# A change to a kernel

A Trainium2 kernel in raw Bass. Each change is traced through the code before it is run; then its result is given, and at the end why.

## The inputs

From the reference program:

~~~python
D_MODEL = 1024
BATCH = 1
SEQ = 256
DEPTH = 2
N_A = DEPTH // 2
N_B = DEPTH - N_A
PLE_DIM = 256
EPS = 1e-6
NEG = -1e30
BIG = 1e30
RET_HEADS = D_MODEL // 256
RET_QK_DIM = D_MODEL // RET_HEADS
RET_V_DIM = 2 * RET_QK_DIM
RET_QK_W = RET_HEADS * RET_QK_DIM
RET_V_W = RET_HEADS * RET_V_DIM
RET_CHUNK = 128
ROPE_BASE = 10000.0
NSA_DK = 128
NSA_DV = 128
NSA_W = 2 * D_MODEL
NSA_HEADS = NSA_W // NSA_DV
NSA_GROUPS = 4
NSA_HPG = NSA_HEADS // NSA_GROUPS
NSA_KV_W = NSA_GROUPS * NSA_DK
CMP_LEN = 32
CMP_STRIDE = 16
CMP_HIDDEN = 256
SEL_BLOCK = 64
N_SEL = 16
WIN = 512
Q_BLOCK = 128
DEPTH_2 = 1
CHUNK = 128
A_GROUPS = 8
A_GROUP_DIM = D_MODEL // A_GROUPS
A_WIDTH = A_GROUPS * A_GROUP_DIM
B_HEADS = 8
B_QK_DIM = 64
B_V_DIM = 2 * B_QK_DIM
B_QK_WIDTH = B_HEADS * 2 * B_QK_DIM
B_WIDTH = B_HEADS * B_V_DIM
ROPE_THETA = 10000.0
LN_EPS = 1e-5
RMS_EPS = 1e-5
DEEPNORM_ALPHA = (2 * DEPTH_2) ** 0.25
DEEPNORM_BETA = (8 * DEPTH_2) ** -0.25
IN_WIDTH = sum(IN_SIZES)
def setup_inputs(seed=0):
    out = dict(first_inputs(seed))
    for name, value in second_inputs(seed + 1).items():
        if name != "x":
            out[name + "_2"] = value
    return out
def setup_inputs(seed=0):
    import zlib
    import numpy as np
    out = dict(_drawn_inputs(seed))
    spreads = {}
    factors = {'ret_norm': 3.101,
     'ret_gn': 6.519,
     'kv_norm': 8.0,
     'cmp_pe_k': 8.0,
     'cmp_pe_v': 26.574,
     'nsa_norm': 8.0,
     'ple_norm': 24.772,
     'final_norm': 3.001,
     'a_ln_g_2': 8.0,
     'a_ln_b_2': 45.459,
     'a_b_s_2': 8.0,
     'b_lam_q1_2': 3.611,
     'b_lam_k1_2': 8.0,
     'b_lam_q2_2': 64.0,
     'b_lam_k2_2': 64.0,
     'b_subln_g_2': 31.88}
    for name, (base, spread) in spreads.items():
        noise = np.random.default_rng([zlib.crc32(name.encode()), seed]).standard_normal(out[name].shape)
        drawn = base * np.exp(spread * noise) if base else spread * noise
        out[name] = __import__('jax').numpy.asarray(drawn.astype(out[name].dtype))
    for name, factor in factors.items():
        out[name] = (out[name] * factor).astype(out[name].dtype)
    return out
~~~

## The kernel

This version passes the check below. Parts that the changes do not touch are left out, as marked.

~~~python
from contextlib import ExitStack
import numpy as np
import concourse.bass as bass
from concourse import mybir
F32 = mybir.dt.float32
F32R = mybir.dt.float32r
I32 = mybir.dt.int32
ALU = mybir.AluOpType
ACT = mybir.ActivationFunctionType
AX_X = mybir.AxisListType.X
P = 128
D = 1024
T = 256
MT = T // P
KD = D // P
PLE = 256
EPS = 1e-6
NEG = -1e30
RH, RQK, RV = 4, 256, 512
NH, NG, HPG, DK = 16, 4, 4, 128
NSA_W = NH * DK
CMP_LEN, CMP_STRIDE, CMP_HID = 32, 16, 256
NCMP = (T - CMP_LEN) // CMP_STRIDE + 1
NBLK = NG * NCMP
SECOND = 64
CMP_ROWS = SECOND + NBLK
NSA_SCALE = float(DK) ** -0.5
BH, BQK, BV = 8, 64, 128
B_SCALE = float(BQK) ** -0.5
AG = 8
EPS2 = 1e-5
LAM_INIT = 0.2
ALPHA = float(2 ** 0.25)
RAW_SLOTS = 3
SPLIT_SLOTS = 4
AHEAD = 3
CH = 2048
MISC = 4
HALF = 512
# ... lines 40 to 69 left out
CONST_ORDER = ["ident", "causal", "upper", "cmp_mask", "cmp_any", "cmp_sum", "inv_freq"]
RET_CONST_ORDER = ["cos", "sin", "decay"]
COLUMNS = {"ret": KD, "ple0": KD, "kv": KD, "nsa": KD, "ple1": KD, "fin": KD, "ret_gn": RH * RV // P,
           "sub_ln": 1, "pe_k": CMP_LEN, "pe_v": CMP_LEN}
class Plan:
    def __init__(self):
        self.sched = []
        self.chunks = []
        self.chunk_of = {}
        self.chunk_no = {}
        self.block_no = {}
        self.misc_no = {}
        self.upto = {}
        self.uses = 0
        self.used_up = {}
        self.done_at = {}
        self.blocks = {}
    def block(self, name, chunks, orient, xt):
        self.blocks[name] = dict(chunks=chunks, orient=orient, xt=xt)
        for chunk in chunks:
            self.chunk_of[chunk[0]] = chunk
    def run(self, name, parts=None):
        b = self.blocks[name]
        n = len(b["chunks"])
        for i in (range(n) if parts is None else parts):
            key = b["chunks"][i][0]
            if key not in self.chunk_no:
# ... lines 97 to 106 left out
        self.upto[name] = len(self.chunks)
        self.done_at[name] = self.uses
    def tile(self, name, m, kh=None):
        for key, _, ks, *_ in self.blocks[name]["chunks"]:
            if kh is not None and ks[0] // 4 != kh:
                continue
            if m == 0:
                self.chunk_no[key] = len(self.chunks)
                self.chunks.append(self.chunk_of[key])
            else:
                self.uses += 1
                self.used_up[self.chunk_no[key]] = self.uses
        self.block_no.setdefault(name, len(self.block_no))
        self.sched.append(("tile", name, m, kh))
        self.upto[name] = len(self.chunks)
        self.done_at[name] = self.uses
    def misc(self, *name):
        self.misc_no[name] = len(self.misc_no)
        self.sched.append(("misc", name))
        self.upto[name] = len(self.chunks)
def weight_blocks(plan, w):
    def std(name, src, col, ktiles, orient, xt, k0=0, kper=4):
        ch = []
        for c in range(ktiles // kper):
            rows = src[(k0 + c * kper) * P:(k0 + (c + 1) * kper) * P, col:col + HALF]
            ch.append(((name, c), rows.rearrange("(k p) n -> p k n", p=P), range(c * kper, (c + 1) * kper),
                       HALF, 0, HALF, True))
        plan.block(name, ch, orient, xt)
# ... lines 135 to 139 left out
    for h in range(RH):
        std(f"ret_v{h}", rw, 2 * D + h * HALF, KD, "nat", "A", kper=4 if h else 2)
        std(f"ret_g{h}", rw, 4 * D + h * HALF, KD, "tr", "A")
    for n, src in enumerate([w["ple_w_emb"][0], w["ple_w_emb"][1], w["w_ple_2"][0]]):
# ... lines 144 to 150 left out
    for i, part in enumerate(["kc", "vc", "ks", "vs", "kw", "vw"]):
        std(part, w["kv_w"], i * HALF, KD, "nat" if part in ("vs", "vw") else "tr", "B")
    for kv in "kv":
        src = w[f"cmp_w1_{kv}"]
# ... lines 155 to 172 left out
def tensor_order(plan):
    r, m = plan.run, plan.misc
    def norm(n, block, filler=None):
        if filler:
            plan.tile(filler, 0)
        m("norm", n, 0, 0)
        m("norm", n, 0, 1)
        if filler:
            plan.tile(filler, 1)
        plan.tile(block, 0, 0)
        m("norm", n, 1, 0)
        m("norm", n, 1, 1)
        plan.tile(block, 0, 1)
        plan.tile(block, 1, 0)
        plan.tile(block, 1, 1)
# ... lines 188 to 204 left out
    r("ret_out0", [2])
    r("ret_out1", [0])
    r("ret_out0", [3])
    r("ret_out1", [1, 2, 3])
    r("emb0_0")
    norm("ple0", "ple0_0", "emb0_1")
# ... lines 211 to 227 left out
    for g in range(NG):
        fill = [(f"nsa_g{g}", 0), (f"nsa_g{g}", 1)]
        fill += [(f"nsa_q{g + 1}", 0), (f"nsa_q{g + 1}", 1)] if g + 1 < NG else [("nsa_out0", 0), ("nsa_out0", 1)]
        for hd in range(HPG):
            m("S", g, 0, hd)
# ... lines 233 to 245 left out
    r("nsa_out0", [2])
    r("nsa_out1", [0, 1, 2])
    r("nsa_out0", [3])
    r("nsa_out1", [3])
    norm("ple1", "ple1_0", "emb2_0")
    r("ple1_1")
    norm("fin", "ple2_0", "emb2_1")
# ... lines 253 to 271 left out
    def take():
        n, c = fill.pop(0)
        r(n, [c])
# ... lines 275 to 298 left out
def xt_order():
# ... lines 300 to 305 left out
    for g in range(NG):
        o += [("PV", g, 0), ("PV", g, 1)]
    o += [("norm", "ple1", m, k) for m in range(MT) for k in range(2)]
    o += [("norm", "fin", m, k) for m in range(MT) for k in range(2)]
    o += [("sa", j) for j in range(4)]
# ... lines 311 to 313 left out
def xt_needed(name, i, j):
    half = min(i, 1)
    two = 2 * half + j // 2
    pairs = {"ret_q": "ret", "ret_k": "ret", "ret_v": "ret", "ret_g": "ret", "ple0_": "ple0", "ple1_": "ple1",
             "nsa_q": "nsa", "nsa_g": "nsa"}
    for k, n in pairs.items():
# ... lines 320 to 340 left out
def build(nc, w, consts, ret_consts, out):
    plan = Plan()
# ... lines 343 to 345 left out
    with ExitStack() as ctx:
        def sb(name, shape, dt=F32):
            return ctx.enter_context(nc.sbuf_tensor(name, shape, dt))
        def sem(name):
            return ctx.enter_context(nc.semaphore(name))
# ... lines 351 to 379 left out
        def carve(name, n, shape=None, start=None):
            a = here[0] if start is None else start
            here[0] = a + n
            assert here[0] <= 15232, (name, here[0])
            regions[name] = a
            ap = arena[:, a:a + n]
            return ap if shape is None else ap.rearrange(shape[0], **shape[1])
        def k3(name, n, a, start=None):
            return carve(name, n, ("p (a b) -> p a b", dict(a=a)), start)
# ... lines 389 to 424 left out
        PT = k3("PT", 5 * 512, 5)
# ... lines 426 to 430 left out
        KINDS = {"s0": 0, "s1": 1, "w0": 2, "w1": 3, "c": 4}
# ... lines 432 to 496 left out
        acc = [[ctx.enter_context(nc.psum_tensor(f"acc{p}{m}", [P, HALF], F32)) for m in range(2)] for p in range(2)]
        mps = [ctx.enter_context(nc.psum_tensor(f"misc{i}", [P, HALF], F32)) for i in range(MISC)]
        def bank(*name):
            return mps[plan.misc_no[name] % MISC]
        def misc_wait(eng, *name):
            i = plan.misc_no[name]
            eng.wait_ge(misc_full[i % MISC], i // MISC + 1)
        def pair(name):
            return acc[plan.block_no[name] % 2]
        def block_wait(eng, name):
            eng.wait_ge(chunk_used, plan.done_at[name])
        nat_no = {n: i for i, n in enumerate(n for n in plan.block_no if plan.blocks[n]["orient"] == "nat")}
        def tile_wait(eng, name, m):
            if m == 0:
                eng.wait_ge(first_tile, nat_no[name] + 1)
            else:
                block_wait(eng, name)
        block_names, misc_names = list(plan.block_no), list(plan.misc_no)
        freed, roots_done = {}, {}
        def signal(semaphore):
            count = [0]
            def on(ins):
                count[0] += 1
                ins.then_inc(semaphore, 1)
                return semaphore, count[0]
            return on
        xn_of = {"ret": xn, "ple0": xn, "kv": xn_kv, "ple1": xn, "fin": xn}
        NORMS = list(xn_of)
        def scores_of(hd, mp, qt):
            at_ = mp * P if qt == 0 else 2 * P + mp * T
            return pd[hd % 2][:, at_:at_ + (qt + 1) * P]
        block = ctx.enter_context(nc.Block())
        broadcast = {"fin": (w["final_norm"].unsqueeze(0), 0), "a_g": (w["a_ln_g_2"], 1), "a_b": (w["a_ln_b_2"], 0),
                     "ln_g": (w["ln_g_2"], 1), "ln_b": (w["ln_b_2"], 0)}
        def cmp_x(half):
            return (xhi, xlo)[half]["A"][:].rearrange("p k t -> p (k t)").rearrange("p (l c) -> p l c", c=P)
# ... lines 533 to 554 left out
            def rsqrt(src, dst, n):
                pool.wait_ge(pow_asked, pows[0] + 1)
                nc.gpsimd.tensor_tensor(dst, src, neg_half[:, 0:n], ALU.pow).then_inc(pow_done, 1)
                pows[0] += 1
            def load_gain(n):
                src, slot = broadcast[n]
                pool.dma_start(gain[slot], src.to_broadcast([P, D])).then_inc(gain_in[slot], 16)
            def load_p(n):
                if n:
                    pool.wait_ge(xt_done, xt_no[("p", n - 1)] + 1)
                pool.dma_start(p_in[:], w["p_T"][n]).then_inc(p_sem, 16)
# ... lines 566 to 595 left out
            load_gain("fin")
            load_gain("a_g")
            pool.wait_ge(h_final, MT)
            load_gain("a_b")
            rsqrt(ms[:], rstd[:], MT)
            for i in range(2):
                pool.wait_ge(zt_done, i + 1)
                pool.wait_ge(ua_done, 2)
                u = ua[:, 4 * i:4 * i + 4]
                nc.gpsimd.tensor_tensor(u, u, zt[i], ALU.mult).then_inc(uz_done, 1)
            pool.wait_ge(va_done, 2)
            load_gain("ln_g")
            load_gain("ln_b")
            for j in range(BH // 2):
                rsqrt(ms4, rs4, 4)
            for m in range(MT):
                rsqrt(ms[:, m:m + 1], rstd[:, m:m + 1], 1)
                if m == 0:
                    roots_done["out"] = pows[0]
                    pool.wait_ge(gain_in[0], 48)
                pool.wait_ge(scaled, m + 1)
                piece = h[:, 0, m * HALF:m * HALF + HALF]
                nc.gpsimd.tensor_tensor(piece, piece, gain[0][:, m * HALF:m * HALF + HALF], ALU.add)\
                    .then_inc(out_ready[0], 1)
        @block.scalar
        def _(act):
            done = [0]
            xts = [0]
            def split_until(n):
                while done[0] < min(n, len(plan.chunks)):
                    c = done[0]
                    key, _, ks, width, *_ = plan.chunks[c]
                    size = len(ks) * width
                    act.wait_ge(raw_in[c % RAW_SLOTS], 16 * (c // RAW_SLOTS + 1))
                    if c >= SPLIT_SLOTS:
                        act.wait_ge(chunk_used, plan.used_up[c - SPLIT_SLOTS])
                    nc.scalar.activation(whi[c % SPLIT_SLOTS][:, 0:size], raw[c % RAW_SLOTS][:, 0:size],
                                         ACT.Copy).then_inc(hi_done, 1)
                    done[0] += 1
            def before_misc(*name, ahead=AHEAD):
                split_until(plan.upto[name] + ahead)
                misc_wait(act, *name)
            def before_block(name):
                split_until(plan.upto[name] + AHEAD)
                block_wait(act, name)
            def hi_of(dst, src):
                nc.scalar.activation(dst, src, ACT.Copy).then_inc(xt_hi, 1)
                xts[0] += 1
            ssq_on, ssq_last = signal(ssq_done), []
            def square(m, nb, piece=None):
                if piece is not None:
                    act.wait_ge(h_piece, piece)
                if ssq_last:
                    act.wait_ge(*ssq_last.pop())
                ssq_last.append(ssq_on(nc.scalar.activation(
                    junk[:, 0:HALF], h[:, m, nb * HALF:nb * HALF + HALF], ACT.Square, scale=float(D) ** -0.5,
                    accum_out=ssq[:, m, nb:nb + 1])))
            def squares(first, nb):
                for m in range(MT):
                    square(m, nb, first + nb * MT + m + 1)
            def norm_hi(n, s):
                for m in range(MT):
                    for kh in range(2):
                        before_misc("norm", n, m, kh, ahead=0 if n == "ret" else 1 + m)
                        norm_hi_part(n, n, s, m, kh)
                        if n == "ret":
                            split_until(2 * m + kh + 1)
            def norm_hi_part(n, g, s, m, kh):
                for k in range(4 * kh, 4 * kh + 4):
                    ins = nc.scalar.activation(xhi[s][:, k, m * P:m * P + P],
                                               bank("norm", n, m, kh)[:, (k % 4) * P:(k % 4) * P + P],
                                               ACT.Copy, scale=cv[g][:, k:k + 1])
                ins.then_inc(xt_hi, 1)
                xts[0] += 1
            def p_hi(n):
                act.wait_ge(p_sem, 16 * (n + 1))
                if n:
                    block_wait(act, f"emb{n - 1}_1")
                hi_of(phi[:], p_in[:])
            junk = arena[:, 8704:8704 + HALF]
            v_on, sg_on, emb_on, sig_on = signal(v_done), signal(sg_done), signal(emb_done), signal(sig_done)
            for m in range(MT):
                act.wait_ge(x_in[m], 16)
                for nb in range(2):
                    square(m, nb)
            act.wait_ge(const_in, 16)
            norm_hi("ret", "A")
            p_hi(0)
            def y_hi(hd):
                for j in range(2):
                    act.wait_ge(y_done, 2 * hd + j + 1)
                    k = 4 * hd + 2 * j
                    hi_of(xhi["BC"[k // KD]][:, k % KD:k % KD + 2, :],
                          ytmp[j].rearrange("p (k t) -> p k t", k=2))
            for hd in range(RH):
                before_block(f"ret_v{hd}")
                if hd >= 2:
                    misc_wait(act, "o", hd - 2, 1)
                for m in range(MT):
                    ins = nc.scalar.activation(ret_v[hd % 2][:, m], pair(f"ret_v{hd}")[m][:], ACT.Copy)
                freed[f"ret_v{hd}"] = v_on(ins)
                if hd:
                    split_until(plan.upto[("onT", hd - 1, 1)] + AHEAD)
                    y_hi(hd - 1)
                before_block(f"ret_g{hd}")
                for j in range(2):
                    ins = nc.scalar.activation(sgT[hd % 2][:, j * HALF:j * HALF + HALF],
                                               pair(f"ret_g{hd}")[j][:], ACT.Silu)
                freed[f"ret_g{hd}"] = sg_on(ins)
            split_until(plan.upto[("onT", RH - 1, 1)] + AHEAD)
            y_hi(RH - 1)
            def emb_copy(n, i):
                before_block(f"emb{n}_{i}")
                for m in range(MT):
                    ins = nc.scalar.activation(embs[n][:, m, i * HALF:i * HALF + HALF],
                                               pair(f"emb{n}_{i}")[m][:], ACT.Copy)
                freed[f"emb{n}_{i}"] = emb_on(ins)
            def ple_gate(n):
                for i in range(2):
                    name = f"ple{n}_{i}"
                    split_until(plan.upto[name] + AHEAD)
                    for m in range(MT):
                        tile_wait(act, name, m)
                        freed[name] = sig_on(nc.scalar.activation(sig[i][:, m], pair(name)[m][:], ACT.Sigmoid))
                    if i == 0 and n < 2:
                        squares(8 * n + 4, 0)
            split_until(plan.upto["ret_out1"] + AHEAD)
            squares(0, 0)
            squares(0, 1)
            emb_copy(0, 0)
            norm_hi("ple0", "A")
            emb_copy(0, 1)
            p_hi(1)
            ple_gate(0)
            def copy_block(name, dsts, on):
                before_block(name)
                for m in range(2):
                    src = pair(name)[m][:]
                    if len(dsts[m].shape) == 3:
                        src = src.rearrange("p (a t) -> p a t", a=dsts[m].shape[1])
                    ins = nc.scalar.activation(dsts[m], src, ACT.Copy)
                freed[name] = on(ins)
            def sparse_attention():
                kv_on, hid_on, hidT_on, cmp_on, bg_on, q_on, gg_on, ex_on, pt_on = (
                    signal(kv_done), signal(hid_done), signal(hidT_done), signal(cmp_done), signal(bg_done), signal(q_done),
                    signal(gg_done), signal(ex_done), signal(pt_done))
                def hidden(kv):
                    before_block("cmp_" + kv)
                    act.wait_ge(hid_zero, 1)
                    for r in (0, SECOND):
                        ins = nc.scalar.activation(hid[r:r + NBLK], pair("cmp_" + kv)[0][r:r + NBLK, 0:CMP_HID],
                                                   ACT.Copy)
                    freed["cmp_" + kv] = hid_on(ins)
                def hidden_T(i):
                    before_misc("hidT", i)
                    freed[("hidT", i)] = hidT_on(nc.scalar.activation(
                        hidT[:, 0:2 * NBLK], bank("hidT", i)[:, 0:2 * NBLK], ACT.Gelu_apprx_tanh))
                def cmp_hi(i):
                    b = blk[i].rearrange("p (l c) -> p l c", c=NBLK)
                    for half in range(2):
                        ins = nc.scalar.activation(cmp_x(half)[:, :, 0:NBLK], b[:, 16 * half:16 * half + 16], ACT.Copy)
                    ins.then_inc(xt_hi, 1)
                    xts[0] += 1
                def queries(g):
                    copy_block(f"nsa_q{g}", [qTg[g % 2][:, 2 * b:2 * b + 2] for b in range(2)], q_on)
                squares(4, 1)
                emb_copy(1, 0)
                norm_hi("kv", "B")
                emb_copy(1, 1)
                copy_block("vs", [vsw[0][:, m] for m in range(MT)], kv_on)
                split_until(plan.upto["kc"] + AHEAD)
                act.wait_ge(blk_done, 1)
                cmp_hi(0)
                copy_block("ks", [ksw[:, 2 * b:2 * b + 2, 0:T] for b in range(2)], kv_on)
                hidden("k")
                act.wait_ge(blk_done, 2)
                cmp_hi(1)
                for kh in range(2):
                    norm_hi_part("kv", "nsa", "C", 0, kh)
                copy_block("kw", [ksw[:, 2 * b:2 * b + 2, T:2 * T] for b in range(2)], kv_on)
                hidden_T(0)
                hidden("v")
                for kh in range(2):
                    norm_hi_part("kv", "nsa", "C", 1, kh)
                p_hi(2)
                before_misc("kcmp")
                freed[("kcmp",)] = cmp_on(nc.scalar.activation(kcmpT[:, 0:NBLK], bank("kcmp")[:, 0:NBLK], ACT.Copy))
                copy_block("vw", [vsw[1][:, m] for m in range(MT)], kv_on)
                hidden_T(1)
                queries(0)
                before_block("nsa_b")
                freed["nsa_b"] = bg_on(nc.scalar.activation(hid[0:3 * NH], pair("nsa_b")[0][0:3 * NH, 0:T],
                                                            ACT.Sigmoid))
                before_misc("vcmp")
                freed[("vcmp",)] = cmp_on(nc.scalar.activation(vcmp[0:NCMP], bank("vcmp")[0:NCMP, :], ACT.Copy))
                def exps(g, qt, hd):
                    each = 3 * HPG
                    act.wait_ge(sc_done, g * 2 * each + (each + HPG + 2 * hd + 2 if qt else 3 * hd + 3))
                    K = T if qt else P
                    for i, src in enumerate([probc[qt][:, hd, 0:NCMP], prob[qt][:, hd, 0, 0:K],
                                             prob[qt][:, hd, 1, 0:K]]):
                        j = 3 * hd + i
                        ins = nc.scalar.activation(src, src, ACT.Exp, bias=nmax[qt][:, j:j + 1], scale=-1.0,
                                                   accum_out=lsum[qt][:, j:j + 1])
                    ex_on(ins)
                def gate(g):
                    name = f"nsa_g{g}"
                    before_block(name)
                    if g >= 2:
                        act.wait_ge(xt_done, xt_no[("PV", g - 2, 1)] + 1)
                    for b in range(2):
                        ins = nc.scalar.activation(sgg[g % 2][:, 2 * b:2 * b + 2],
                                                   pair(name)[b][:].rearrange("p (a t) -> p a t", a=2), ACT.Silu)
                    freed[name] = gg_on(ins)
                def probsT(g, qt):
                    for kind in (("s0", "w0", "c"), ("s0", "s1", "w0", "w1", "c"))[qt]:
                        before_misc("PT", g, qt, kind)
                        n = NCMP if kind == "c" else P
                        freed[("PT", g, qt, kind)] = pt_on(nc.scalar.activation(
                            PT[0:n, KINDS[kind]], bank("PT", g, qt, kind)[0:n, :], ACT.Copy))
                def y_hi_g(g, qt):
                    act.wait_ge(yg_done, g * MT + qt + 1)
                    k = (g % 2) * HPG
                    hi_of(xhi["AB"[g // 2]][:, k:k + HPG, qt * P:qt * P + P], sgg[g % 2][:, :, qt * P:qt * P + P])
                for g in range(NG):
                    for hd in range(HPG):
                        split_until(plan.upto[("S", g, 0, hd)] + AHEAD)
                        exps(g, 0, hd)
                    for hd in range(HPG):
                        split_until(plan.upto[("S", g, 1, hd)] + AHEAD)
                        exps(g, 1, hd)
                    gate(g)
                    probsT(g, 0)
                    split_until(plan.upto[("PV", g, 0)] + AHEAD)
                    y_hi_g(g, 0)
                    probsT(g, 1)
                    if g + 1 < NG:
                        queries(g + 1)
                    split_until(plan.upto[("PV", g, 1)] + AHEAD)
                    y_hi_g(g, 1)
                split_until(plan.upto["nsa_out1"] + AHEAD)
                squares(8, 0)
                squares(8, 1)
                emb_copy(2, 0)
                norm_hi("ple1", "C")
                ple_gate(1)
            sparse_attention()
            def second_block():
                va_on, ua_on, zt_on, qkT_on, vh_on, dx_on, aT_on, ob_on, sz_on, gt_on = (
                    signal(va_gelu), signal(ua_done), signal(zt_done), signal(qkT_done), signal(vh_done),
                    signal(dx_done), signal(aT_done), signal(ob_copied), signal(sz_done), signal(gt_done))
                squares(12, 1)
                norm_hi("fin", "A")
                emb_copy(2, 1)
                ple_gate(2)
                def block_to(name, dsts, func, on):
                    before_block(name)
                    for m in range(2):
                        src = pair(name)[m][:]
                        if len(dsts[m].shape) == 3:
                            src = src.rearrange("p (a t) -> p a t", a=dsts[m].shape[1])
                        ins = nc.scalar.activation(dsts[m], src, func)
                    freed[name] = on(ins)
                split_until(plan.upto["va0"] + AHEAD)
                act.wait_ge(h_final, MT)
                for i in range(2):
                    block_to(f"va{i}", [va[:, m, i * HALF:i * HALF + HALF] for m in range(MT)], ACT.Gelu, va_on)
                for i in range(2):
                    block_to(f"ua{i}", [ua[:, 4 * i + 2 * b:4 * i + 2 * b + 2] for b in range(2)], ACT.Gelu, ua_on)
                act.wait_ge(trig_ready, 1)
                trig_on = signal(trig_done)
                trig_on(nc.scalar.activation(rot[:, 1], turns[2], ACT.Sin))
                trig_on(nc.scalar.activation(turns[3], turns[2], ACT.Sin, scale=0.5))
                split_until(plan.upto["za0"] + AHEAD)
                act.wait_ge(h_piece, 20)
                def gated_a(j):
                    split_until(plan.upto[("sa", j)] + AHEAD)
                    act.wait_ge(ys_done, j + 1)
                    hi_of(xhi["B"][:, 2 * j:2 * j + 2, :], sat[j % 2].rearrange("p (k t) -> p k t", k=2))
                for i in range(2):
                    block_to(f"za{i}", [zt[i][:, 2 * b:2 * b + 2] for b in range(2)], ACT.Silu, zt_on)
                    gated_a(2 * i)
                    gated_a(2 * i + 1)
                def to_heads(which, i):
                    dst = {"qT": q2T, "kT": k2T}[which]
                    for j in range(2):
                        before_misc(which, i, j)
                        k = 4 * i + 2 * j
                        freed[(which, i, j)] = qkT_on(nc.scalar.activation(
                            dst[:, k:k + 2, :], bank(which, i, j)[:].rearrange("p (k t) -> p k t", k=2), ACT.Copy))
                for i in range(2):
                    to_heads("qT", i)
                    block_to(f"vh{i}", [vh[:, m, i * HALF:i * HALF + HALF] for m in range(MT)], ACT.Copy, vh_on)
                    to_heads("kT", i)
                act.wait_ge(lam_ready, 1)
                signal(lam_done)(nc.scalar.activation(lams[:, 2:4], lams[:, 0:2], ACT.Exp))
                gt = [0]
                def gate_tmp(name, tr):
                    u = gt[0]
                    gt[0] += 1
                    split_until(plan.upto[name] + AHEAD)
                    if u >= 2:
                        act.wait_ge(gt_used, u - 1)
                    g = gtmp[u % 2]
                    block_to(name, [g[:, m * HALF:m * HALF + HALF] for m in range(2)], ACT.Sigmoid, gt_on)
                def exps(hd):
                    act.wait_ge(d_done, 4 * hd + 4)
                    for mp in range(2):
                        for qt in range(2):
                            src = scores_of(hd, mp, qt)
                            j = 2 * mp + qt
                            ins = nc.scalar.activation(src, src, ACT.Exp, bias=nm[hd % 2][:, j:j + 1], scale=-1.0,
                                                       accum_out=ls[hd % 2][:, j:j + 1])
                    dx_on(ins)
# ... lines 910 to 931 left out
                        freed[("aT", j)] = aT_on(nc.scalar.activation(aT[j % 2], bank("aT", j)[:, 0:384], ACT.Copy))
                    elif kind == "ob":
                        before_misc("ob", j)
                        ob_on(nc.scalar.activation(ob, bank("ob", j)[:], ACT.Copy))
                    elif kind == "obT":
                        split_until(plan.upto[st[1]] + AHEAD)
                        act.wait_ge(yb_done, j + 1)
                        hi_of(xhi["C"][:, 2 * j:2 * j + 2, :], sz[:, 2 * j:2 * j + 2, :])
                split_until(len(plan.chunks))
                act.wait_ge(centred, 1)
                act.wait_ge(pow_done, roots_done["out"])
                for b in range(2):
                    piece = h[:, 0, b * HALF:b * HALF + HALF]
                    nc.scalar.activation(piece, piece, ACT.Copy, scale=rstd[:, 0:1]).then_inc(scaled, 1)
            second_block()
        @block.vector
        def _(dve):
            done = [0]
            xts = [0]
            n_pow = [0]
            step_on, h_on, sT_on, on_on, y_on = (signal(dve_step), signal(h_piece), signal(sT_done),
                                                 signal(on_done), signal(y_done))
            xt_on, rope_on, xn_on = signal(xt_done), signal(rope_done), signal(xn_done)
            def split_until(n):
                while done[0] < min(n, len(plan.chunks)):
                    c = done[0]
                    key, _, ks, width, *_ = plan.chunks[c]
                    size = len(ks) * width
                    dve.wait_ge(hi_done, c + 1)
                    nc.vector.tensor_tensor(wlo[c % SPLIT_SLOTS][:, 0:size], raw[c % RAW_SLOTS][:, 0:size],
                                            whi[c % SPLIT_SLOTS][:, 0:size].bitcast(F32),
                                            ALU.subtract).then_inc(lo_done, 1)
                    done[0] += 1
            def link(ins):
                reached = step_on(ins)
                dve.wait_ge(*reached)
                return reached
            def before_misc(*name, ahead=AHEAD):
                split_until(plan.upto[name] + ahead)
                misc_wait(dve, *name)
            def before_block(name):
                split_until(plan.upto[name] + AHEAD)
                block_wait(dve, name)
            def lo_of(name, dst, src, hi):
                assert xt_no[name] == xts[0], name
                xts[0] += 1
                dve.wait_ge(xt_hi, xts[0])
                ins = nc.vector.tensor_tensor(dst, src, hi.bitcast(F32), ALU.subtract)
                return xt_on(ins)
            def ask_pow(ins):
                ins.then_inc(pow_asked, 1)
                n_pow[0] += 1
                return pow_done, n_pow[0]
            def norm_stats(n, m):
                dve.wait_ge(ssq_done, 4 * NORMS.index(n) + (3 + m if n != "ret" else 2 + 2 * m))
                return ask_pow(nc.vector.scalar_tensor_tensor(out=ms[:, m:m + 1], in0=ssq[:, m, 0:1], scalar=EPS,
                                                              in1=ssq[:, m, 1:2], op0=ALU.add, op1=ALU.add))
            def norm_rows(n, m, asked):
                dve.wait_ge(*asked)
                xn_on(nc.vector.tensor_scalar(xn_of[n][:, m], h[:, m], rstd[:, m:m + 1], None, ALU.mult))
            def norm_lo(n, s):
                for m in range(MT):
                    for kh in range(2):
                        before_misc("norm", n, m, kh, ahead=0 if n == "ret" else 1 + m)
                        norm_lo_part(n, n, s, m, kh)
                        if n == "ret":
                            split_until(2 * m + kh + 1)
            def norm_lo_part(n, g, s, m, kh):
                name = ("norm", g, m, kh)
                assert xt_no[name] == xts[0], name
                xts[0] += 1
                dve.wait_ge(xt_hi, xts[0])
                for k in range(4 * kh, 4 * kh + 4):
                    ins = nc.vector.scalar_tensor_tensor(
                        out=xlo[s][:, k, m * P:m * P + P], in0=bank("norm", n, m, kh)[:, (k % 4) * P:(k % 4) * P + P],
                        scalar=cv[g][:, k:k + 1], in1=xhi[s][:, k, m * P:m * P + P].bitcast(F32),
                        op0=ALU.mult, op1=ALU.subtract)
                freed[("norm", n, m, kh)] = xt_on(ins)
            def p_lo(n):
                lo_of(("p", n), plo[:], p_in[:], phi[:])
            def residual(names, n):
                for i, name in enumerate(names):
                    split_until(plan.upto[name] + AHEAD)
                    for m in range(MT):
                        tile_wait(dve, name, m)
                        piece = h[:, m, i * HALF:i * HALF + HALF]
                        freed[name] = h_on(nc.vector.tensor_tensor(piece, piece, pair(name)[m][:], ALU.add))
                        if i == 1 and m == 0:
                            asked = norm_stats(n, 0)
                finish_norm(n, asked)
            def finish_norm(n, asked):
                norm_rows(n, 0, asked)
                norm_rows(n, 1, norm_stats(n, 1))
            def ple_add(n, norm):
                for i in range(2):
                    split_until(plan.upto[f"ple{n}_{i}"] + AHEAD)
                    dve.wait_ge(emb_done, 2 * n + 2 if n < 2 else 6)
                    for m in range(MT):
                        dve.wait_ge(sig_done, 4 * n + 2 * i + m + 1)
                        s = sig[i][:, m]
                        link(nc.vector.tensor_tensor(s, s, embs[n][:, m, i * HALF:i * HALF + HALF], ALU.mult))
                        piece = h[:, m, i * HALF:i * HALF + HALF]
                        if norm:
                            h_on(nc.vector.tensor_tensor(piece, piece, s, ALU.add))
                        else:
                            h_on(nc.vector.scalar_tensor_tensor(out=piece, in0=piece, scalar=ALPHA, in1=s,
                                                                op0=ALU.mult, op1=ALU.add))
                        if norm and i == 1 and m == 0:
                            asked = norm_stats(norm, 0)
                if norm:
                    finish_norm(norm, asked)
            norm_rows("ret", 0, norm_stats("ret", 0))
            norm_rows("ret", 1, norm_stats("ret", 1))
            norm_lo("ret", "A")
            p_lo(0)
            dve.wait_ge(rconst_in, 16)
            two = [P, 2, T]
            cos2, sin2 = rc["cos"].unsqueeze(1).to_broadcast(two), rc["sin"].unsqueeze(1).to_broadcast(two)
            for i in range(2):
                for which, dst in (("q", ret_qT), ("k", ret_kT)):
                    name = f"ret_{which}{i}"
                    before_block(name)
                    for j in range(2):
                        ps = pair(name)[j][:].rearrange("p (a t) -> p a t", a=2)
                        nc.vector.tensor_tensor(rope1.rearrange("p (a t) -> p a t", a=2), ps, cos2, ALU.mult)
                        ins = nc.vector.tensor_tensor(rope2.rearrange("p (a t) -> p a t", a=2), ps, sin2, ALU.mult)
                        freed[name] = link(ins)
                        k = 2 * (2 * i + j)
                        nc.vector.tensor_tensor(dst[:, k], rope1[:, 0:T], rope2[:, T:2 * T], ALU.subtract)
                        ins = nc.vector.tensor_tensor(dst[:, k + 1], rope1[:, T:2 * T], rope2[:, 0:T], ALU.add)
                        dve.wait_ge(*rope_on(ins))
            def decay(hd):
                before_misc("sT", hd)
                ps = bank("sT", hd)
                tab = rc["decay"][:, hd * 2 * P:(hd + 1) * 2 * P]
                nc.vector.tensor_tensor(sTd[hd % 2][:, 0:T], ps[:, 0:T], tab, ALU.mult)
                ins = nc.vector.tensor_tensor(sTd[hd % 2][:, T:T + P], ps[:, T:T + P], tab[:, 0:P], ALU.mult)
                freed[("sT", hd)] = sT_on(ins)
            def group_norm(hd):
                for m in range(MT):
                    before_misc("o", hd, m)
                    link(nc.vector.bn_stats(stat[:, 0, m], bank("o", hd, m)[:]))
                    link(nc.vector.bn_aggr(aggr[:, m], stat[:, 0, m]))
                dve.wait_ge(*ask_pow(nc.vector.tensor_scalar(small[:, 0:2], aggr[:, :, 1], EPS, None, ALU.add)))
                if hd:
                    misc_wait(dve, "onT", hd - 1, 1)
                for m in range(MT):
                    ins = nc.vector.tensor_scalar(on[:, m], bank("o", hd, m)[:], aggr[:, m, 0:1],
                                                  small[:, 2 + m:3 + m], ALU.subtract, ALU.mult)
                freed[("o", hd, 0)] = freed[("o", hd, 1)] = on_on(ins)
            def gated(hd):
                dve.wait_ge(sg_done, hd + 1)
                for j in range(2):
                    before_misc("onT", hd, j)
                    ps = bank("onT", hd, j)
                    for f in range(2):
                        kt = 4 * hd + 2 * j + f
                        ft = 2 * j + f
                        ins = nc.vector.scalar_tensor_tensor(
                            out=ytmp[j][:, f * T:f * T + T], in0=ps[:, f * T:f * T + T],
                            scalar=cv["ret_gn"][:, kt:kt + 1], in1=sgT[hd % 2][:, ft * T:ft * T + T],
                            op0=ALU.mult, op1=ALU.mult)
# ... lines 1094 to 1104 left out
            gated(RH - 1)
            residual(["ret_out0", "ret_out1"], "ple0")
            norm_lo("ple0", "A")
            p_lo(1)
            ple_add(0, "kv")
            def sparse_attention():
                blk_on, sc_on, pr_on, yg_on = (
                    signal(blk_done), signal(sc_done), signal(pr_done), signal(yg_done))
                def cmp_lo(i):
                    name = ("cmp", "kv"[i])
                    assert xt_no[name] == xts[0], name
                    xts[0] += 1
                    dve.wait_ge(xt_hi, xts[0])
                    b = blk[i].rearrange("p (l c) -> p l c", c=NBLK)
                    for half in range(2):
                        x = cmp_x(half)
                        ins = nc.vector.tensor_tensor(x[:, :, SECOND:CMP_ROWS], b[:, 16 * half:16 * half + 16],
                                                      x[:, :, 0:NBLK].bitcast(F32), ALU.subtract)
                    xt_on(ins)
                def blocks(i, name):
                    before_block(name)
                    pe_rows = cv[("pe_k", "pe_v")[i]]
                    dst = blk[i].rearrange("p (l g n) -> p l g n", l=CMP_LEN, g=NG)
                    for b in range(2):
                        ps = pair(name)[b]
                        whole = ps[:]
                        win = bass.AP(whole.tensor, whole.offset,
                                      [whole.ap[0], (1, CMP_LEN), (T, 2), (CMP_STRIDE, NCMP)])
                        add = pe_rows.unsqueeze(2).unsqueeze(3).to_broadcast([P, CMP_LEN, 2, NCMP])
                        ins = nc.vector.tensor_tensor(dst[:, :, 2 * b:2 * b + 2, :], win, add, ALU.add)
                    freed[name] = blk_on(ins)
# ... lines 1136 to 1152 left out
                def scores(g, qt):
                    K = T if qt else P
                    mask = cv["causal"][:, T - K:T]
                    def compressed(src, hh):
                        return sc_on(nc.vector.tensor_tensor_reduce(
                            out=probc[qt][:, hh, 0:NCMP], in0=src, in1=cv["cmp_mask"][:, qt * NCMP:(qt + 1) * NCMP],
                            scale=-NSA_SCALE, scalar=3e38, op0=ALU.add, op1=ALU.min,
                            accum_out=nmax[qt][:, 3 * hh:3 * hh + 1]))
# ... lines 1161 to 1176 left out
                def weigh(g, qt):
                    K = T if qt else P
                    dve.wait_ge(ex_done, (g * MT + qt + 1) * HPG)
                    link(nc.vector.reciprocal(rsc[qt], lsum[qt]))
                    link(nc.vector.tensor_tensor(rsc[qt], rsc[qt], bgate[:, qt, 3 * HPG * g:3 * HPG * (g + 1)],
                                                 ALU.mult))
                    r = rsc[qt].rearrange("p (h i) -> p h i", i=3)
                    nc.vector.tensor_tensor(probc[qt][:, :, 0:NCMP], probc[qt][:, :, 0:NCMP],
                                            r[:, :, 0:1].to_broadcast([P, HPG, NCMP]), ALU.mult)
                    reached = pr_on(nc.vector.tensor_tensor(
                        prob[qt], prob[qt], r[:, :, 1:3].unsqueeze(3).to_broadcast([P, HPG, 2, K]), ALU.mult))
                    dve.wait_ge(*reached)
                def gated_g(g, qt):
                    before_misc("PV", g, qt)
                    dve.wait_ge(gg_done, g + 1)
                    y = sgg[g % 2][:, :, qt * P:qt * P + P]
                    reached = yg_on(nc.vector.tensor_tensor(
                        y, bank("PV", g, qt)[:].rearrange("p (h q) -> p h q", h=HPG), y, ALU.mult))
                    freed[("PV", g, qt)] = reached
                    k = (g % 2) * HPG
                    s = "AB"[g // 2]
                    lo_of(("PV", g, qt), xlo[s][:, k:k + HPG, qt * P:qt * P + P], y,
                          xhi[s][:, k:k + HPG, qt * P:qt * P + P])
                for g in range(NG):
# ... lines 1201 to 1206 left out
                    gated_g(g, 1)
                residual(["nsa_out0", "nsa_out1"], "ple1")
                norm_lo("ple1", "C")
                ple_add(1, "fin")
            sparse_attention()
            def second_block():
# ... lines 1213 to 1256 left out
                for i in range(2):
                    link(nc.vector.tensor_tensor(lamv[:, 2 * i], lamv[:, 2 * i], lamv[:, 2 * i + 1], ALU.mult))
                    ins = nc.vector.tensor_reduce(lams[:, i:i + 1], lamv[:, 2 * i], AX_X, ALU.add)
                    if i == 0:
                        link(ins)
                    else:
                        lam_on(ins)
                link(nc.vector.tensor_scalar(sub_gain, cv["sub_ln"], 1.0 - LAM_INIT, None, ALU.mult))
# ... lines 1265 to 1299 left out
                def scores(hd, mp):
                    before_misc("D", hd, mp)
                    ps = bank("D", hd, mp)
                    for qt in range(2):
                        K = (qt + 1) * P
                        j = 2 * mp + qt
                        reached = d_on(nc.vector.tensor_tensor_reduce(
                            out=scores_of(hd, mp, qt), in0=ps[:, qt * P:qt * P + K], in1=cv["causal"][:, T - K:T],
                            scale=-B_SCALE, scalar=3e38, op0=ALU.add, op1=ALU.min,
                            accum_out=nm[hd % 2][:, j:j + 1]))
                    freed[("D", hd, mp)] = reached
                def combine(hd):
                    r = rl[hd % 2]
                    dve.wait_ge(dx_done, hd + 1)
                    link(nc.vector.reciprocal(r, ls[hd % 2]))
                    link(nc.vector.tensor_scalar(r[:, 2:4], r[:, 2:4], lams[:, 4:5], None, ALU.mult))
                    for qt in range(2):
                        p0, p1 = scores_of(hd, 0, qt), scores_of(hd, 1, qt)
                        link(nc.vector.tensor_scalar(p1, p1, r[:, 2 + qt:3 + qt], None, ALU.mult))
                        ins = nc.vector.scalar_tensor_tensor(out=p0, in0=p0, scalar=r[:, qt:qt + 1], in1=p1,
                                                             op0=ALU.mult, op1=ALU.add)
                        link(ins) if qt == 0 else a_on(ins)
                gt = [0]
                def gate_ready(name):
                    split_until(plan.upto[name] + AHEAD)
                    dve.wait_ge(gt_done, gt[0] + 1)
                    g = gtmp[gt[0] % 2]
                    gt[0] += 1
                    return g
# ... lines 1329 to 1405 left out
        def _(pe):
            def operand(blk, k, m0, m1):
                s = blk["xt"]
                if s == "P":
                    return phi[:, k, m0:m1], plo[:, k, m0:m1]
                if len(s) == 2:
                    s, k = s[k // KD], k % KD
                return xhi[s][:, k, m0:m1], xlo[s][:, k, m0:m1]
            def chunk(name, i, first, last):
# ... lines 1415 to 1438 left out
                for j, k in enumerate(ks):
# ... lines 1440 to 1459 left out
                    elif blk["orient"] == "gate":
# ... lines 1461 to 1464 left out
                        ins = nc.tensor.matmul(o, lo[:, j], xh, start=False, stop=stop)
                    else:
                        x = cmp_x(k // 16)[:, k % 16, 0:CMP_ROWS]
                        o = ps[0][0:CMP_ROWS, 0:CMP_HID]
# ... lines 1469 to 1503 left out
            def transposes(dst, srcs):
                for i, (s, n) in enumerate(srcs):
                    ins = nc.tensor.transpose(dst[:, i * P:i * P + P], s, ident)
                return ins
            def misc(name):
# ... lines 1509 to 1519 left out
                elif kind == "sT":
                    hd = name[1]
                    pe.wait_ge(rope_done, 4 + 4 * (hd // 2))
                    for m in range(MT):
                        o = ps[:, 0:T] if m == 0 else ps[:, T:T + P]
                        for j in range(2):
                            ins = nc.tensor.matmul(o, ret_kT[:, 2 * hd + j, m * P:m * P + P],
                                                   ret_qT[:, 2 * hd + j, m * P:T], start=(j == 0), stop=(j == 1))
                elif kind == "o":
# ... lines 1529 to 1532 left out
                    if m == 0:
                        ins = nc.tensor.matmul(ps[:], s[:, 0:P], v[:, 0], start=True, stop=True)
                    else:
                        nc.tensor.matmul(ps[:], s[:, P:2 * P], v[:, 0], start=True, stop=False)
                        ins = nc.tensor.matmul(ps[:], s[:, 2 * P:3 * P], v[:, 1], start=False, stop=True)
# ... lines 1538 to 1565 left out
                elif kind == "S":
# ... lines 1567 to 1570 left out
                    if qt == 0:
# ... lines 1572 to 1574 left out
                        ins = nc.tensor.matmul(ps[:, 2 * P:2 * P + NCMP], q, kcmpT[:, g * NCMP:(g + 1) * NCMP],
                                               start=True, stop=True)
                    else:
                        ins = nc.tensor.matmul(ps[:], q, ksw[:, g], start=True, stop=True)
                elif kind == "Sc":
# ... lines 1580 to 1583 left out
                elif kind == "PT":
                    g, qt, key = name[1:]
                    pe.wait_ge(pr_done, g * MT + qt + 1)
                    for hd in range(HPG):
                        if key == "c":
                            ins = nc.tensor.transpose(ps[0:NCMP, hd * P:hd * P + P], probc[qt][:, hd, 0:NCMP], ident)
                        else:
                            a, kt = "sw".index(key[0]), int(key[1])
                            ins = nc.tensor.transpose(ps[:, hd * P:hd * P + P],
# ... lines 1593 to 1649 left out
            for step in plan.sched:
                if step[0] == "chunk":
                    chunk(*step[1:])
                elif step[0] == "tile":
                    tile(*step[1:])
                else:
                    misc(step[1])
_WEIGHTS = ['x', 'ret_w_in', 'ret_w_out', 'kv_w', 'cmp_w1_k', 'cmp_w2_k', 'cmp_w1_v', 'cmp_w2_v', 'nsa_w_in',
# ... lines 1658 to 1660 left out
def kernel(**inputs):
# ... lines 1662 to 1667 left out
    def give(name, a):
        arrays[f"in_{name}_dram"] = a
        return nc.dram_tensor(f"in_{name}_dram", a.shape, _mybir.dt.from_np(a.dtype), kind="ExternalInput").ap()
# ... lines 1671 to 1673 left out
    def columns(v):
        return _np.reshape(v, (-1, P)).T
    ple_norm = _np.asarray(inputs["ple_norm"])
    cols = {"ret": inputs["ret_norm"], "ple0": ple_norm[0], "kv": inputs["kv_norm"], "nsa": inputs["nsa_norm"],
            "ple1": ple_norm[1], "fin": inputs["final_norm"], "ret_gn": inputs["ret_gn"],
            "sub_ln": inputs["b_subln_g_2"], "pe_k": inputs["cmp_pe_k"], "pe_v": inputs["cmp_pe_v"]}
    consts = give("consts", _np.ascontiguousarray(_np.concatenate(
# ... lines 1681 to 1686 left out
    out = nc.dram_tensor("out_0_dram", (1, T, D), _mybir.dt.float32, kind="ExternalOutput").ap()
# ... lines 1688 to 1691 left out
~~~

## The check

Each version is built for the chip and then run in the instruction-level simulator with its race detector on. The run must end, and the outputs must be finite and agree with the reference within bounds. A version can fail by a data race, a semaphore race, a deadlock, NaN or inf, wrong values, a read of memory that it has not written, or a refusal by the build. The simulator fills memory that was never written with NaN and refuses most reads of bytes that still belong to an earlier tile. The race detector takes semaphore waits and drains, with what follows from them, as order. Queue order serves between TensorE's matmuls and transposes, except in the row-tile case below; on another engine it does not order a compute instruction's write after an earlier compute instruction's read, whatever the distance. It also counts as data races, when nothing orders them, two engines on one PSUM bank and 32-partition quadrant, reads included; two matmuls from different row tiles of one tiling mode into one bank and quadrant; and two Pool instructions in which different Q7 cores both read or both write the same 16 partitions, the cores being counted from each operand's start partition. A wait on an engine's compute instruction covers its earlier compute instructions. Most reads of SBUF or PSUM bytes last written under another tensor's name are refused, padding included.

## Change 1, to the kernel above

~~~diff
--- before.py
+++ after.py
@@ -659,7 +659,7 @@
                         before_misc("norm", n, m, kh, ahead=0 if n == "ret" else 1 + m)
                         norm_hi_part(n, n, s, m, kh)
                         if n == "ret":
-                            split_until(2 * m + kh + 1)
+                            split_until((1, 3, 4, 4)[2 * m + kh])
             def norm_hi_part(n, g, s, m, kh):
                 for k in range(4 * kh, 4 * kh + 4):
                     ins = nc.scalar.activation(xhi[s][:, k, m * P:m * P + P],
@@ -713,13 +713,13 @@
             def ple_gate(n):
                 for i in range(2):
                     name = f"ple{n}_{i}"
-                    split_until(plan.upto[name] + AHEAD)
+                    split_until(plan.upto[name] + (AHEAD if i == 0 else 1))
                     for m in range(MT):
                         tile_wait(act, name, m)
                         freed[name] = sig_on(nc.scalar.activation(sig[i][:, m], pair(name)[m][:], ACT.Sigmoid))
                     if i == 0 and n < 2:
                         squares(8 * n + 4, 0)
-            split_until(plan.upto["ret_out1"] + AHEAD)
+            split_until(plan.upto["ret_out1"] + 1)
             squares(0, 0)
             squares(0, 1)
             emb_copy(0, 0)
@@ -833,11 +833,11 @@
                         queries(g + 1)
                     split_until(plan.upto[("PV", g, 1)] + AHEAD)
                     y_hi_g(g, 1)
-                split_until(plan.upto["nsa_out1"] + AHEAD)
+                split_until(plan.upto["nsa_out1"] + 1)
                 squares(8, 0)
                 squares(8, 1)
+                norm_hi("ple1", "C")
                 emb_copy(2, 0)
-                norm_hi("ple1", "C")
                 ple_gate(1)
             sparse_attention()
             def second_block():
@@ -995,7 +995,7 @@
                         before_misc("norm", n, m, kh, ahead=0 if n == "ret" else 1 + m)
                         norm_lo_part(n, n, s, m, kh)
                         if n == "ret":
-                            split_until(2 * m + kh + 1)
+                            split_until((1, 3, 4, 4)[2 * m + kh])
             def norm_lo_part(n, g, s, m, kh):
                 name = ("norm", g, m, kh)
                 assert xt_no[name] == xts[0], name
@@ -1011,7 +1011,7 @@
                 lo_of(("p", n), plo[:], p_in[:], phi[:])
             def residual(names, n):
                 for i, name in enumerate(names):
-                    split_until(plan.upto[name] + AHEAD)
+                    split_until(plan.upto[name] + 1)
                     for m in range(MT):
                         tile_wait(dve, name, m)
                         piece = h[:, m, i * HALF:i * HALF + HALF]
@@ -1024,7 +1024,7 @@
                 norm_rows(n, 1, norm_stats(n, 1))
             def ple_add(n, norm):
                 for i in range(2):
-                    split_until(plan.upto[f"ple{n}_{i}"] + AHEAD)
+                    split_until(plan.upto[f"ple{n}_{i}"] + (AHEAD if i == 0 else 1))
                     dve.wait_ge(emb_done, 2 * n + 2 if n < 2 else 6)
                     for m in range(MT):
                         dve.wait_ge(sig_done, 4 * n + 2 * i + m + 1)
~~~

### Trace

1. Hunks in order.
   - Scalar `norm_hi`, "ret" only: chunk targets become 1, 3, 4, 4 instead of 1, 2, 3, 4 (`raw`, `whi`, `hi_done`).
   - Scalar `ple_gate`: the i=1 split goes to upto+1 instead of +3.
   - Scalar, before `squares(0, 0)`: `ret_out1` +1.
   - Scalar, end of attention: `nsa_out1` +1, and `norm_hi("ple1", "C")` moves ahead of `emb_copy(2, 0)` (`xt_hi`, `emb_done`, `embs[2]`, `xhi["C"]`, an acc pair).
   - Vector `norm_lo`, "ret": the same 1, 3, 4, 4 (`wlo`, `lo_done`).
   - Vector `residual`: +1 for each name.
   - Vector `ple_add`: i=1 uses +1.
   No address, shape or operand changes. The lines that issue the raw loads are left out, as are `chunk`, `tile` and most of `misc`.

2. First norm: can chunk 2 or 3 be demanded too soon? Trips on Scalar are: hi part (0,0), split to 1; (0,1), split to 3; (1,0), split to 4; (1,1), nothing new. Chunks 1 and 2 sit in raw slots 1 and 2 and need `raw_in` of 16 each. Chunk 3 reuses slot 0 and needs `raw_in[0]` of 32, so its reload must follow the lo part of chunk 0. Vector does that after its (0,0) part: it waits `xt_hi` 1, subtracts, then `split_until(1)` waits `hi_done` 1. Scalar supplied both before (0,1). The `if c >= SPLIT_SLOTS` wait starts at chunk 4, so none applies here. Vector's split to 3 waits `hi_done` 3, which Scalar reaches before its (1,0) part. Vector's split to 4 waits `hi_done` 4, reached after (1,0). Each wait points to something earlier in the other queue, so no cycle appears on the printed lines. Whether the loader has a further wait is not visible.

3. Are split sequences still the same on both engines? `done` advances one chunk at a time and each chunk is still written once with one increment. Targets only decide where in the queue the instruction stands. The values `hi_done >= c+1`, `raw_in` 16*(c//3+1) and `used_up[c-4]` keep their meaning. The last `split_until(len(plan.chunks))` on Scalar still sweeps up the rest.

4. Does less lookahead starve TensorE around the retention outputs? The order is `ret_out0`[2], `ret_out1`[0], `ret_out0`[3], `ret_out1`[1,2,3]. Let V be the count after `ret_out0`[3]. Vector at i=0 splits to V+1, then waits for `ret_out0` tile 0. The chunks that result needs have indices up to V-1, all split. At i=1 it splits to V+4, covering `ret_out1`'s last three (V..V+2) and index V+3, which is `emb0_0`'s. Scalar splits to the same V+4 before `squares(0, 0)`, so Vector's `hi_done` is met before Scalar waits on `h_piece`. No chunk needed by an awaited result is left behind.

5. The three-slot raw ring is the tight place: Scalar may lead Vector by three. In `emb_copy(0, 0)` Scalar splits to upto+3. If `emb0_0` is one chunk (its block lines are left out), upto is V+4 and the last index is V+6, whose slot needs the lo part of V+3. Vector did exactly that in `residual` i=1. With more chunks Vector still moves on: its remaining waits are on `ret_out1`'s tiles, whose chunks are split, on `ssq_done`, given by `squares(0, 0)` and `squares(0, 1)` ahead of `emb_copy`, on the pow that Pool gives, and then `before_misc` in `norm_lo`, which splits before it waits for the bank. Tight, but it progresses.

6. `ple_gate` and `ple_add`, i=1. Both wait only for results of `ple{n}_1`, whose chunks lie below upto. For n=1 the next chunk is `emb2_1`, included by the +1, and `norm_hi("fin")` adds one beyond it before waiting. For n=0 the schedule after `ple0_0` is partly left out; yet `emb_copy(1, 0)` and Vector's norm code split for themselves before waiting. For n=2 `before_block` and `before_misc` do likewise, where printed.

7. The swap. Could `norm_hi("ple1")` need something that `emb_copy(2, 0)` provides? The TensorE order is `emb2_0` tile 0, norm (0,0), (0,1), `emb2_0` tile 1, `ple1_0` (0, kh 0), norm (1,0), (1,1), then the other `ple1_0` tiles, then `ple1_1`. Let U be the count after `emb2_0`'s chunks; take one chunk, index U-1. `nsa_out1` +1 splits index U-1 on both engines. For m=0, ahead 1 gives U+1, so index U, the kh 0 chunk of `ple1_0`, is ready before TensorE meets it. For m=1, upto is U+1 and ahead 2 gives U+3; index U+2 waits `used_up[U-2]`, an `nsa_out1` chunk already consumed. None of these needs the copy.

8. PSUM in the swap. `nsa_out0`, `nsa_out1`, `emb2_0`, `ple1_0`, `ple1_1` take consecutive `block_no`, so `emb2_0` shares a pair with `nsa_out0` and `ple1_1`, and `ple1_0` shares with `nsa_out1`. Is there a ring? The only pair user held back by the late copy is `ple1_1`, scheduled after norm (1,1). Scalar finishes `norm_hi` from norm (1,1), then copies, then `ple1_1` may start. The pair for `ple1_0` is released by Vector's `h_on` in `residual`. The misc banks are released by `norm_lo`, which needs `xt_hi`, now available sooner. That breaks the suspected ring.

9. Count check. `freed["emb2_0"]` is still the fifth `emb_on`, as `norm_hi` does not touch `emb_done`. `xts` order is unchanged because `emb_copy` does not use it. Vector's `ple_add(1)` asks `emb_done` 4, and `ple_add(2)` asks 6, so neither reads `embs[2]` before the copy.

10. Did a dropped or delayed wait carry an ordering? `norm_hi` writes `xhi["C"]` after `misc_wait`; that TensorE completion covers its earlier reads of C. The PSUM page of the Trainium skill says matmuls complete in program order, so the signal is sound. `xlo["C"]` rests on the same wait plus `xt_hi`. `junk` at arena 8704 is written after `h_piece`, itself after a TensorE tile of the output projection, so earlier users of that arena on TensorE are behind it. `whi` and `wlo` reuse keeps its explicit `chunk_used` wait through `hi_done`. The late `embs[2]` write still has `block_wait`; other tenants of those bytes are in left-out lines.

11. Forecast: the change moves independent split work and one copy without altering counts. The riskiest access is the `emb2_0` accumulator read placed after the norm; it is closed by `freed[f"emb{n}_{i}"] = emb_on(ins)` together with `ple1_1` standing after norm (1,1). The remaining doubt is in the unseen loader and schedule lines. A pass is expected.

Verdict before the run: it passes the check (chance of passing: 88 in 100).

### Result

The version passed the check.

## Why change 1 passed

A near version deadlocked:

~~~text
DeadlockException: Deadlock detected!
simulate(): machine quiescent with 16 timeline(s) still parked — deadlock:
  Core 0: DVE waits for ACT, ACT waits for DVE.
  Core 0: DVE is stuck at I-2309 (TensorTensor, kernel.py:961): hi_done (Sem103) is 88 and must be >= 89. ACT I
~~~

From that version to this one:

~~~diff
--- before.py
+++ after.py
@@ -1012,5 +1012,5 @@
             def residual(names, n):
                 for i, name in enumerate(names):
-                    split_until(plan.upto[name] + (AHEAD if i == 0 else 1))
+                    split_until(plan.upto[name] + 1)
                     for m in range(MT):
                         tile_wait(dve, name, m)
~~~

The tight place is Vector's first split in `residual(["nsa_out0", "nsa_out1"], "ple1")`. The order ends `nsa_out0`[3], `nsa_out1`[3]. Call the chunk count after the former W; then `plan.upto["nsa_out1"]` is W+1.

Scalar runs `split_until(plan.upto["nsa_out1"] + 1)`, reaching W+2, and then `squares(8, 0)` waits on `h_piece`. Only Vector's `h_on` in `residual` gives that. Vector must therefore need no more than `hi_done` W+2 before those adds. With `split_until(plan.upto[name] + 1)` it asks W+1 for the first name and W+2 for the second.

The near version's `(AHEAD if i == 0 else 1)` asks W+3 for the first name. Scalar stops one short and waits for Vector. The message's 88 against 89 fits W = 86, and its TensorTensor fits the subtract in Vector's `split_until`. The ACT side is cut off, so the `h_piece` wait is likely, not named.

The retention outputs differ: three chunks follow `ret_out0`[3], so V+3 stays within Scalar's V+4. In the original, Scalar's +AHEAD reached W+4 and covered W+3. The rule comes from the code's semaphore counts.

On a chip. No chip run of this version is shown, and a pass in the simulator leaves that open.

The trace in hindsight. The forecast was right. Step 4 decided the lookahead question, but ran only the retention outputs, where even the old W+3-style target would fit: V+3 against V+4. The sparse outputs, the place of the near deadlock, got no such count for Vector's first name: W+1 against Scalar's W+2. Step 7 covered only the second name.

Step 6 is false in "Both wait only for results of `ple{n}_1`": after the i=1 add for m=0, `norm_stats` also waits on `ssq_done`, and on Pool's power through `finish_norm`. Those waits are met, as the run shows.

The other counts recompute, including U+1, U+3 and the fifth `emb_on`. Steps 2, 5, 6, 8 and 10 rested partly on left-out lines; the pass settles their doubts for the simulator only.

To carry over. When the lookahead of paired split loops on two engines is cut, compare, for every call of a shared helper, the follower's chunk target with the leader's last target before the leader waits on the follower; one call site passing says nothing of another with a different chunk order.
